# A change to a kernel

A Trainium2 kernel in raw Bass. Each change is traced through the code before it is run; then its result is given, and at the end why.

## The inputs

From the reference program:

~~~python
D_MODEL = 1024
BATCH = 1
SEQ = 512
DEPTH = 2
GRID_W = 64
CTX_LEN = 256
D_MIX = D_MODEL
GROUP_W = D_MIX // 4
HEAD_DIM = 64
NA_HEADS = GROUP_W // HEAD_DIM
NA_WIN_ROWS = 8
NA_WIN_COLS = 16
CONV_CH = GROUP_W
CONV_K = 31
GQA_Q_HEADS = GROUP_W // HEAD_DIM
GQA_KV_HEADS = GQA_Q_HEADS // 2
DIFF_HEADS = 4
DIFF_QK_DIM = GROUP_W // (2 * DIFF_HEADS)
DIFF_V_DIM = 2 * DIFF_QK_DIM
N_EXPERTS = 16
D_EXPERT = D_MODEL
EC_CAPACITY_FACTOR = 2
Q_BLOCK = 128
ROPE_BASE = 10000.0
EPS = 1e-6
IN_SPLITS = (
    NA_HEADS * HEAD_DIM, NA_HEADS * HEAD_DIM, NA_HEADS * HEAD_DIM,
    2 * CONV_CH,
    GQA_Q_HEADS * HEAD_DIM, GQA_KV_HEADS * HEAD_DIM, GQA_KV_HEADS * HEAD_DIM,
    2 * DIFF_HEADS * DIFF_QK_DIM, 2 * DIFF_HEADS * DIFF_QK_DIM, DIFF_HEADS * DIFF_V_DIM,
)
D_IN = sum(IN_SPLITS)
IN_OFFSETS = tuple(int(v) for v in np.cumsum(IN_SPLITS)[:-1])
kernel_name = "hybrid_parallel_group_diffusion_block"
~~~

The reference program's inputs, by name, type and shape:

~~~text
x: float32 [1, 512, 1024]
c: float32 [1, 1024]
ctx: float32 [1, 256, 1024]
c_ctx: float32 [1024]
norm1_g: float32 [2, 1024]
w_mod: float32 [2, 1024, 6144]
b_mod: float32 [2, 6144]
w_in: float32 [2, 1024, 2560]
na_rpb: float32 [2, 4, 15, 31]
conv_dw_w: float32 [2, 31, 256]
conv_dw_b: float32 [2, 256]
conv_ln_g: float32 [2, 256]
conv_ln_b: float32 [2, 256]
conv_pw_w: float32 [2, 256, 256]
conv_pw_b: float32 [2, 256]
gqa_qn_g: float32 [2, 64]
gqa_kn_g: float32 [2, 64]
diff_lq1: float32 [2, 32]
diff_lk1: float32 [2, 32]
diff_lq2: float32 [2, 32]
diff_lk2: float32 [2, 32]
diff_norm_g: float32 [2, 64]
w_out: float32 [2, 1024, 1024]
norm2_g: float32 [2, 1024]
w_router: float32 [2, 1024, 16]
w_gate: float32 [2, 16, 1024, 1024]
w_up: float32 [2, 16, 1024, 1024]
w_down: float32 [2, 16, 1024, 1024]
final_g: float32 [1024]
~~~

## The kernel

This version passes the check below. Parts that the changes do not touch are left out, as marked.

~~~python
from contextlib import ExitStack
import math
import numpy as np
import concourse.bass as bass
from concourse import mybir
F32 = mybir.dt.float32
ALU = mybir.AluOpType
ACT = mybir.ActivationFunctionType
AX = mybir.AxisListType
P = 128
D = 1024
KD = D // P
LAT, CTX = 512, 256
TOK = LAT + CTX
TL, TC = LAT // P, CTX // P
LAYERS = 2
GRID_W, ROWS = 64, LAT // 64
# ... lines 18 to 22 left out
E = 16
# ... lines 24 to 26 left out
BLK = 512
MOD_BLOCKS = 6 * D // BLK
IN_BLOCKS = 5
OUT_BLOCKS = D // BLK
# ... lines 31 to 33 left out
SMALL = {}
# ... lines 35 to 38 left out
    SMALL[_name] = (_at, _at + _n)
    _at += _n
SMALL_N = _at
# ... lines 42 to 57 left out
TAB_AT = ACC_AT + max(2 * ACCW, TOK + 2 * LAT)
TA_AT = TAB_AT + 4 * LAT
TB_AT = TA_AT + TOK
BIAS_DR = 14
BT_AT = WORK_AT
EX_AT = BT_AT + 4 * BIAS_DR * GRID_W
PT_AT = EX_AT + 3 * TOK
# ... lines 65 to 87 left out
def program(nc, a, out):
    ctx = ExitStack()
    with ctx:
# ... lines 91 to 96 left out
        small = sb("small", [P, LAYERS, SMALL_N])
# ... lines 98 to 100 left out
        cond_w = sb("cond_w", [P, KD, 32])
        mod = sb("mod", [P, LAYERS, 48, 2])
# ... lines 103 to 110 left out
        ps = ctx.enter_context(nc.psum_tensor("ps", [P, 8, 512], F32))
        route = nc.dram_tensor("route", [E, 2, TOK], F32, kind="Internal").ap()
        def view(at, *shape, parts=P):
            n = int(np.prod(shape))
            v = arena[0:parts, at:at + n]
            if len(shape) == 2:
                v = v.rearrange("p (a b) -> p a b", b=shape[1])
            if len(shape) == 3:
                v = v.rearrange("p (a b c) -> p a b c", b=shape[1], c=shape[2])
            return v
        def sm(l, name):
            lo, hi = SMALL[name]
            return small[:, l, lo:hi]
        def cst(name, parts=P):
            lo, hi = CONST[name]
            return const[0:parts, lo:hi]
# ... lines 127 to 137 left out
        rope_tmp = [view(ACC_AT + TOK + i * LAT, LAT) for i in range(2)]
        bt = view(BT_AT, 4, BIAS_DR * GRID_W)
        ex = view(EX_AT, 3, TOK)
        pt = view(PT_AT, TOK)
        qst = view(QST_AT, 16, P)
        pw = view(PW_AT, 2, 256)
        otok = view(OT_AT, TOK)
        utok = view(UTOK_AT, 6, D)
        gl, gc = view(GL_AT, TL, P), view(GC_AT, TC, 64)
        s_lat, s_ctx = view(SL_AT, LAT), view(SC_AT, CTX)
        yl, yc = view(YL_AT, D), view(YC_AT, D)
# ... lines 149 to 155 stand in the diff
        he = [view(HE_AT + i * KD * 64, KD, 64) for i in range(3)]
        h_tok = [view(HTOK_AT + i * 512, 512) for i in range(3)]
        filled = [ctx.enter_context(nc.semaphore(f"filled{s}")) for s in range(RING)]
        used = [ctx.enter_context(nc.semaphore(f"used{s}")) for s in range(RING)]
        names = ("loaded x_loaded stored cond_tanh cond_done mod_mm mod_cp mod_pk mod_ev self0 gain_done lam_dot lam_exp fin_mm fin_sq "
                 "fin_root fin_rinv fin_out").split()
        sig = {n: ctx.enter_context(nc.semaphore(n)) for n in names}
        SINCE = {}
        for names_, n_ in (("n1_sq n1_mm n1_pre n1_u n2_sq n2_mm n2_pre n2_u o_mm o_ev", 8), ("t_mm t_ev", 15),
                           ("v_mm v_ev", 18), ("z_done c_sq c_lin c_tanh c_pw c_out dn_sq dn_mm dn_root dn_done", 2),
# ... lines 166 to 171 left out
        def since(n, l):
            return l * SINCE[n]
# ... lines 174 to 176 left out
        ATTN = {"q_st": (10, 10), "s_mm": (16, 16), "s_max": (16, 16), "s_exp": (16, 16), "p_diff": (4, 4), "t_mm": (24, 12),
                "t_dve": (12, 12), "t_act": (12, 0), "o_mm": (12, 12), "o_ev": (12, 12), "y_mm": (2, 2), "y_ev": (2, 2),
# ... lines 179 to 183 left out
        for l in range(LAYERS):
            for n in per_layer:
                sig[n, l] = ctx.enter_context(nc.semaphore(f"{n}_{l}"))
# ... lines 187 to 216 stand in the diff
            return TOK if (l == 0 or kind == "k") else LAT
        HN = [(4, "q"), (5, "q"), (6, "k")]
# ... lines 219 to 240 left out
        def _(sp):
            sp.dma_start(cond[:], a["cond"]).then_inc(sig["loaded"], 16)
            sp.dma_start(const[:], a["const"]).then_inc(sig["loaded"], 16)
            sp.dma_start(small[:], a["small"]).then_inc(sig["loaded"], 16)
            def fill(n, src):
                s = n % RING
# ... lines 247 to 270 stand in the diff
            for k in range(KD):
                sp.wait_ge(sig["fin_out"], k + 1)
                sp.dma_start(out[:, k, :], u[:, k, 0:LAT]).then_inc(sig["stored"], 16)
            sp.wait_ge(sig["stored"], 16 * KD)
        @block.tensor
        def _(pe):
            def ready(n, p3=None):
                s = n % RING
                v = 16 * (n // RING + 1)
                pe.wait_ge(filled[s], v if p3 is None else p3 * 48 + v)
                return ring[:, s, :, :]
            def release(held, p3=0):
                if held:
# ... lines 284 to 315 stand in the diff
                    for t0, n, c in parts:
                        mm = pe.matmul(ps[:, c, 0:n], cst("ones_d"), ex[:, k % 2, t0:t0 + n],
                                       start=k == 0, stop=k == KD - 1)
                    mm.then_inc(sig[which + "_mm", l], 1)
            pe.wait_ge(sig["loaded"], 48)
            for l in range(LAYERS):
# ... lines 322 to 339 stand in the diff
                        kind, _, ct, _ = T_TILES[step[1]]
                        if nt >= 2:
                            pe.wait_ge(sig["t_ev", l], since("t_ev", l) + nt - 1)
                        b = 2 * (nt % 2)
                        halves = [(0, LAT, b)] + ([(LAT, CTX, b + 1)] if t_width(l, kind) > LAT else [])
                        for k in range(KD):
                            for t0, n, bb in halves:
                                mm = pe.matmul(ps[:, bb, 0:n], w[:, k, P * ct:P * ct + P], u[:, k, t0:t0 + n],
# ... lines 348 to 355 stand in the diff
                        if nv >= 2:
                            pe.wait_ge(sig["v_ev", l], since("v_ev", l) + nv - 1)
                        for k in range(KD):
                            if nv == 0:
                                pe.wait_ge(sig["n1_u", l], since("n1_u", l) + k + 1)
                            mm = pe.matmul(ps[:, 4 + nv % 2, 0:cn], u[:, k, P * t:P * t + P],
# ... lines 362 to 369 stand in the diff
                            for t0, n, c in pc:
                                s0 = t0 + (2 * HALO if c else 0)
                                mm = pe.matmul(ps[:, 6 + c, 0:n], cst("ones_c"), acc[:, j, s0:s0 + n],
                                               start=j == 0, stop=j == 1)
                        mm.then_inc(sig["c_mean", l], 1)
                    elif what == "c_var":
                        pe.wait_ge(sig["c_sq", l], since("c_sq", l) + 2)
                        for j in range(2):
                            for t0, n, c in pc:
                                mm = pe.matmul(ps[:, 6 + c, 0:n], cst("ones_c"), tmp[j][:, t0:t0 + n],
# ... lines 380 to 394 left out
                    elif what == "hn":
                        pe.wait_ge(sig["t_ev", l], since("t_ev", l) + len(T_TILES))
                        pe.wait_ge(sig["c_out", l], since("c_out", l) + 2)
                        for i, (tile, g) in enumerate(HN):
                            pe.wait_ge(sig["hn_sq", l], since("hn_sq", l) + i + 1)
                            wd = t_width(l, g)
                            for t0, n, c in parts_of(0)[:1 if wd == LAT else 2]:
                                mm = pe.matmul(ps[:, (0, 2, 6)[i] + c, 0:n], cst("ones_h"), hn_tmp[i][:, t0:t0 + n],
                                               start=True, stop=True)
                            mm.then_inc(sig["hn_mm", l], 1)
                    elif what == "rope":
                        i = step[1]
# ... lines 407 to 410 left out
                            pe.wait_ge(sig["rp_done", l], since("rp_done", l) + i - 1)
                        if i >= 4:
# ... lines 413 to 423 stand in the diff
                for kind in kinds(l):
                    s, s0 = at_sem, attn_since(l, kind)
# ... lines 426 to 429 left out
                    def outputs_transposed(it):
                        pe.wait_ge(s["o_ev"], s0["o_ev"] + it * 12 + 12)
                        for x in range(6):
                            mm = pe.transpose(ps[:, 6 + x // 4, P * (x % 4):P * (x % 4) + P],
                                              otok[:, P * x:P * x + P], cst("ident"))
                            if x in (3, 5):
                                mm.then_inc(s["y_mm"], 1)
                    def tile(it, first):
# ... lines 438 to 448 left out
                        for i in range(12):
# ... lines 450 to 460 left out
                            for x, kt in enumerate(ktiles):
                                if i and x == 4:
                                    pe.wait_ge(s["o_ev"], it * 12 + (s0["o_ev"] + i))
                                mm = pe.transpose(ps[:, 6 + x // 4, P * (x % 4):P * (x % 4) + P],
                                                  src[:, P * x:P * x + P], cst("ident"))
                                if x in (3, len(ktiles) - 1):
                                    mm.then_inc(s["t_mm"], 1)
# ... lines 468 to 473 left out
                            if i and not lat:
                                pe.wait_ge(s["o_ev"], it * 12 + (s0["o_ev"] + i))
# ... lines 476 to 479 left out
                            mm.then_inc(s["o_mm"], 1)
# ... lines 481 to 487 left out
                wp = parts_of(0)[:2 - l]
                for i in range(2):
                    pe.wait_ge(sig["dn_sq", l], since("dn_sq", l) + i + 1)
                    for t0, n, c in wp:
                        mm = pe.matmul(ps[:, 2 * i + c, 0:n], cst("ones_h"), ex[:, i, t0:t0 + n], start=True, stop=True)
# ... lines 493 to 516 stand in the diff
                for k in range(KD):
                    pe.wait_ge(sig["n2_u", l], since("n2_u", l) + k + 1)
                    for g in range(nt // 2):
                        mm = pe.matmul(ps[32 * g:32 * g + 32, 2, 0:256], wr[:, E * k:E * k + 32],
                                       u[:, k, 256 * g:256 * g + 256], start=k == 0, stop=k == KD - 1,
                                       tile_position=(0, 32 * g))
                mm.then_inc(sig["r_grp", l], 1)
                pe.wait_ge(sig["r_cpy", l], since("r_cpy", l) + 1)
                for x in range(2):
                    mm = pe.transpose(ps[:, 3, P * x:P * x + 16 * nt], rt[0:16 * nt, P * x:P * x + P],
                                      cst("ident", 16 * nt)[:, 0:16 * nt])
                mm.then_inc(sig["r_mm", l], 1)
                pe.wait_ge(sig["o_ev", l], since("o_ev", l) + 8)
                for x in range(2 * nt):
                    if x >= 2:
                        pe.wait_ge(sig["ut_ev", l], since("ut_ev", l) + x - 1)
                    for y in range(4):
                        mm = pe.transpose(ps[:, 4 + x % 2, P * y:P * y + P],
                                          u[:, 4 * (x % 2) + y, P * (x // 2):P * (x // 2) + P], cst("ident"))
                    mm.then_inc(sig["ut_mm", l], 1)
                pe.wait_ge(sig["r_aff", l], since("r_aff", l) + 1)
                for t in range(nt):
# ... lines 539 to 545 stand in the diff
                mm.then_inc(sig["r_ptr", l], 1)
                both = l == 0
                XW = 192 if both else P
                pe.wait_ge(sig["ut_ev", l], since("ut_ev", l) + 2 * nt)
                pe.wait_ge(sig["mod_ev"], 2 * MOD_BLOCKS)
                xe = [view(XE_AT + i * KD * 192, KD, XW) for i in range(2)]
# ... lines 552 to 569 left out
                def block_products(i, bank, cols, stationary, w):
                    for k in range(KD):
                        for c in range(2):
# ... lines 573 to 576 left out
                            for e in range(2):
                                g = 32 * (2 * c + e)
                                mm = pe.matmul(ps[g:g + 32, bank, cols:cols + 256], stationary(k, 2 + e),
                                               w[e][:, k, 256 * c:256 * c + 256], start=k == 0, stop=k == KD - 1,
                                               tile_position=(0, g))
                        if k == 1:
                            while held:
                                release(held.pop(0))
                    return mm
                pe.wait_ge(sig["e_clear", l], 1)
                gather(0, 0)
                with pe.Fori(0, PAIRS // 2) as pp:
# ... lines 589 to 595 stand in the diff
                            x0 = (0, 128, 64, 96)[i] if both else 64 * i
                            return xe[buf][:, k, x0:x0 + (64 if i < 2 else 32)]
                        def hidden(k, i):
                            return he[i][:, k, :] if i < 2 else he[2][:, k, 32 * (i - 2):32 * (i - 2) + 32]
                        def transpose_h(i):
                            pe.wait_ge(sig["e_h", l], pp * (2 * NI) + NI * half_p + i + 1)
                            for q in range(4):
                                mm = pe.transpose(ps[:, 2 * i, P * q:P * q + P], h_tok[i][:, P * q:P * q + P], cst("ident"))
                            mm.then_inc(sig["e_ht"], 1)
                        for x in range(4):
                            half, gu = x // 2, x % 2
                            w = []
                            for e in range(2):
# ... lines 609 to 612 left out
                                if not both:
                                    held = [(n, sig["e_gu", l], pp * 16 + 8 * half_p + 2 * x + e + 1)]
                            if x == 3:
                                transpose_h(0)
                            if both:
# ... lines 618 to 621 left out
                                held = [(n0 + 2 * x + e, sig["e_cgu"], pp * 8 + 4 * half_p + x + 1) for e in range(2)]
                        dn = 0
                        for dh in range(2):
                            w = []
                            for i in range(NI):
# ... lines 627 to 634 left out
                                if i == 2:
                                    held = [(n0 + 8 + 2 * dh + e, sig["e_dn", l], count) for e in range(2)]
                                elif not both:
                                    held = [(n, sig["e_dn", l], count)]
# ... lines 639 to 660 left out
        def _(act):
            act.wait_ge(sig["loaded"], 48)
            act.activation(cond_t[:], cond[:], ACT.Tanh, scale=0.5).then_inc(sig["cond_tanh"], 1)
            def norm(which, l, parts):
                for k in range(KD):
                    if k >= 2:
                        act.wait_ge(sig[which + "_mm", l], since(which + "_mm", l) + k - 1)
                    if which == "n2":
                        act.wait_ge(sig["o_ev", l], since("o_ev", l) + k + 1)
# ... lines 670 to 674 left out
                act.activation(ex[:, 2, 0:t1], bank2(0, t1), ACT.Sqrt, bias=cst("eps")).then_inc(sig[which + "_root", l], 1)
# ... lines 676 to 682 left out
            for l in range(LAYERS):
                if l == 0:
                    act.wait_ge(sig["x_loaded"], 16)
                    act.wait_ge(sig["lam_dot"], 2 * LAYERS)
# ... lines 687 to 689 left out
                nt = nv = 0
                pc = parts_of(0)[:2 - l]
                wc = pc[-1][0] + pc[-1][1]
                for step in P_STEPS:
                    what = step[0]
                    if what == "t":
# ... lines 696 to 698 left out
                        act.wait_ge(sig["t_mm", l], since("t_mm", l) + nt + 1)
# ... lines 700 to 708 left out
                    elif what == "v":
                        _, _, cn, v0 = V_COLS[step[1]]
                        act.wait_ge(sig["v_mm", l], since("v_mm", l) + nv + 1)
# ... lines 712 to 721 left out
                    elif what == "c_var":
                        act.wait_ge(sig["c_var", l], since("c_var", l) + 1)
                        act.activation(tmp[2][:, 0:wc], bank2(6, wc), ACT.Sqrt,
                                       bias=cst("eps")).then_inc(sig["c_root", l], 1)
# ... lines 726 to 732 left out
                    elif what == "c_pw":
                        co = step[1]
                        act.wait_ge(sig["c_pw", l], since("c_pw", l) + co + 1)
                        act.activation(conv_y[:, co, 0:wc], bank2(6, wc), ACT.Identity, scale=0.5,
                                       bias=sm(l, "pw_b")[:, co:co + 1]).then_inc(sig["c_out", l], 1)
# ... lines 738 to 741 left out
                    elif what == "hn":
                        for i, (tile, g) in enumerate(HN):
                            wd = t_width(l, g)
                            act.wait_ge(sig["hn_mm", l], since("hn_mm", l) + i + 1)
                            act.activation(hn_tmp[i][:, 0:wd], bank2((0, 2, 6)[i], wd), ACT.Sqrt,
                                           bias=cst("eps")).then_inc(sig["hn_root", l], 1)
                act.wait_ge(sig["v_mm", l], since("v_mm", l) + nv)
                act.activation(u[:, 2:4, 0:wc], conv_y[:, :, 0:wc], ACT.Copy).then_inc(sig["c_y", l], 1)
                for kind in kinds(l):
# ... lines 751 to 761 left out
                    def tile(it, first):
                        def exp(j):
# ... lines 764 to 772 left out
                        for i in range(12):
                            if lat:
                                act.wait_ge(s["t_mm"], it * 24 + (s0["t_mm"] + 2 * i + 2))
# ... lines 776 to 786 left out
                for i in range(2):
                    act.wait_ge(sig["dn_mm", l], since("dn_mm", l) + i + 1)
                    act.activation(ex[:, i, 0:wc], bank2(2 * i, wc), ACT.Sqrt, bias=cst("eps")).then_inc(sig["dn_root", l], 1)
                act.wait_ge(sig["dn_done", l], since("dn_done", l) + 2)
                norm("n2", l, parts_of(l, True))
                nt = TL + (TC if l == 0 else 0)
                act.wait_ge(sig["r_cp", l], since("r_cp", l) + 1)
                act.activation(lg[:, 0:nt, :], lg[:, 0:nt, :], ACT.Exp).then_inc(sig["r_exp", l], 1)
# ... lines 795 to 799 left out
                act.activation(afft[:, 0:P * nt], psf[0:E, 0:P * nt], ACT.Copy, scale=0.5).then_inc(sig["r_afft", l], 1)
# ... lines 801 to 809 left out
                act.wait_ge(sig["ut_ev", l], since("ut_ev", l) + 2 * nt)
# ... lines 811 to 850 left out
            for k in range(KD):
                act.wait_ge(sig["e_acc", LAYERS - 1], 8 * (PAIRS - 1) + k + 1)
# ... lines 853 to 856 left out
            act.activation(ex[:, 2, 0:LAT], ps[:, 0, :], ACT.Sqrt, bias=cst("eps")).then_inc(sig["fin_root"], 1)
        @block.vector
        def _(dve):
            selfs = {}
            def link(ins, key):
                selfs[key] = selfs.get(key, 0) + 1
                ins.then_inc(sig[key], 1)
                dve.wait_ge(sig[key], selfs[key])
            dve.wait_ge(sig["loaded"], 48)
            for l in range(LAYERS):
                lv = sm(l, "lam").rearrange("p (a b) -> p a b", b=DQ)
                for i in range(2):
                    dve.tensor_tensor_reduce(ex[:, i, 0:DQ], lv[:, 2 * i, :], lv[:, 2 * i + 1, :], 1.0, 0.0, ALU.mult,
                                             ALU.add, lam[:, 2 * l + i:2 * l + i + 1]).then_inc(sig["lam_dot"], 1)
                    dve.wait_ge(sig["lam_dot"], 2 * l + i + 1)
            dve.wait_ge(sig["cond_tanh"], 1)
            link(dve.scalar_tensor_tensor(cond[:], cond_t[:], 1.0, cond[:], ALU.add, ALU.mult), "self0")
            link(dve.tensor_scalar(cond[:], cond[:], 0.5, None, ALU.mult), "self0")
            dve.tensor_copy(cond_w[:, :, :].rearrange("p k (r c) -> p k r c", c=2),
                            cond[:].unsqueeze(2).to_broadcast([P, KD, 16, 2])).then_inc(sig["cond_done"], 1)
            dve.wait_ge(sig["lam_exp"], 1)
            for l in range(LAYERS):
# ... lines 879 to 894 stand in the diff
                                         ALU.mult).then_inc(sig["gain_done"], 1)
                dve.wait_ge(sig["gain_done"], 2 * l + i + 1)
# ... lines 897 to 904 left out
                                                        ex[:, 2, t0:t0 + n], ALU.mult, ALU.mult)
                    last.then_inc(sig[which + "_pre", l], 1)
# ... lines 907 to 913 stand in the diff
                    make_gain(l, 1)
# ... lines 915 to 920 stand in the diff
                    dve.wait_ge(sig["t_ev", l], since("t_ev", l) + place("t", 6 + j) + 1)
                    for t0, n, c in pc:
                        z0 = t0 + HALO + (2 * HALO if c else 0)
                        last = dve.scalar_tensor_tensor(z[:, j, z0:z0 + n], th[:, j, t0:t0 + n], 1.0, a_raw[:, j, t0:t0 + n],
                                                        ALU.add, ALU.mult)
                    last.then_inc(sig["z_done", l], 1)
                n = ACCW if l == 0 else LAT
                taps = sm(l, "taps").rearrange("p (j t) -> p j t", t=TAPS)
                dve.wait_ge(sig["z_done", l], since("z_done", l) + 2)
                for j in range(2):
                    dve.tensor_scalar(acc[:, j, 0:n], z[:, j, 0:n], taps[:, j, 0:1], sm(l, "dw_b")[:, j:j + 1], ALU.mult,
                                      ALU.add).then_inc(sig["tap", l], 1)
                with dve.Fori(1, TAPS) as i:
                    for j in range(2):
                        dve.wait_ge(sig["tap", l], i * 2 + j - 1)
                        dve.scalar_tensor_tensor(acc[:, j, 0:n], z[:, j, bass.ds(i, n)], taps[:, j, bass.ds(i, 1)],
                                                 acc[:, j, 0:n], ALU.mult, ALU.add).then_inc(sig["tap", l], 1)
# ... lines 938 to 971 left out
                for i, (tile, _, tb) in enumerate(ROPE):
# ... lines 973 to 975 left out
                    link(dve.tensor_tensor(qk[:, tile, 0:LAT], qk[:, tile, 0:LAT], tab[:, tb, :], ALU.mult), me)
                    dve.wait_ge(sig["rp_done", l], since("rp_done", l) + i + 1)
# ... lines 978 to 984 stand in the diff
                    s, s0 = at_sem, attn_since(l, kind)
                    lat = kind == "lat"
                    k0, kn, trips = (0, TOK, TL) if lat else (LAT, CTX, TC)
                    SELF = (4 if lat else 0) + 12 + 8
                    def tile(it):
# ... lines 990 to 1008 left out
                        def difference(i):
                            j1 = last_score[i]
                            j0 = j1 - 1
                            dve.wait_ge(s["s_exp"], it * 16 + (s0["s_exp"] + j1 + 1))
# ... lines 1013 to 1020 left out
                        for i in range(12):
                            n = LAT if lat else CTX
                            dve.wait_ge(s["t_mm"], it * (24 if lat else 12) + (s0["t_mm"] + (2 if lat else 1) * i + 1))
# ... lines 1024 to 1031 left out
                            dve.wait_ge(s["o_mm"], it * 12 + (s0["o_mm"] + i + 1))
                            o0 = HD * (i % 2)
                            dve.tensor_scalar(otok[:, HD * i:HD * i + HD], ps[:, 7, o0:o0 + HD], rsum[:, j:j + 1], None,
                                              ALU.mult).then_inc(s["o_ev"], 1)
# ... lines 1036 to 1043 left out
                wc = TOK if l == 0 else LAT
                for i in range(2):
                    dve.wait_ge(sig["dn_root", l], since("dn_root", l) + i + 1)
# ... lines 1047 to 1053 stand in the diff
                                                        mod[:, l, 16 + i, c:c + 1], h[:, i, t0:t0 + n], ALU.mult, ALU.add)
                    last.then_inc(sig["o_ev", l], 1)
                dve.wait_ge(sig["o_ev", l], since("o_ev", l) + 8)
                norm("n2", l, parts_of(l, True))
                nt = TL + (TC if l == 0 else 0)
                dve.wait_ge(sig["r_grp", l], since("r_grp", l) + 1)
                dve.tensor_copy(rt[0:16 * nt, :], ps[0:16 * nt, 2, 0:256]).then_inc(sig["r_cpy", l], 1)
                dve.wait_ge(sig["r_mm", l], since("r_mm", l) + 1)
                lgv = lg[:, 0:nt, :]
# ... lines 1063 to 1075 left out
                wt = P * nt
# ... lines 1077 to 1083 left out
                for t0, n, cap in groups:
                    link(dve.tensor_tensor_scan(cum[:, t0:t0 + n], wrk[:, t0:t0 + n], wrk[:, t0:t0 + n], 0.0, ALU.add,
                                                ALU.max), me)
# ... lines 1087 to 1093 stand in the diff
                dve.wait_ge(sig["r_ptr", l], since("r_ptr", l) + 1)
                link(dve.tensor_copy(ptok[:, 0:nt, 0:E], ps[:, 3, 0:E * nt].rearrange("p (t e) -> p t e", e=E)), me)
                def one_hot(cnt, off):
                    dve.wait_ge(sig["e_xmm", l], cnt * 8)
                    last = dve.tensor_tensor(gl[:, :, :].rearrange("p t (e j) -> p t e j", j=64),
                                             cst("iota").unsqueeze(1).unsqueeze(1).to_broadcast([P, TL, 2, 64]),
                                             ptok[:, 0:TL, bass.ds(off, 2)].unsqueeze(3).to_broadcast([P, TL, 2, 64]),
                                             ALU.is_equal)
                    if both:
                        last = dve.tensor_tensor(gc[:, :, :].rearrange("p t (e j) -> p t e j", j=32),
                                                 cst("iota")[:, 0:32].unsqueeze(1).unsqueeze(1).to_broadcast([P, TC, 2, 32]),
# ... lines 1105 to 1145 left out
        def _(pool):
            for l in range(LAYERS):
# ... lines 1148 to 1156 left out
                for kind in kinds(l):
# ... lines 1158 to 1168 left out
                    if kind == "lat":
                        pool.wait_ge(sig["bias_ld", l], since("bias_ld", l) + 16)
                        btv = bt[:, :, :].rearrange("p h (m w) -> p (h m) w", w=GRID_W)
                        pool.tensor_tensor(btv, btv, cst("mask").unsqueeze(1).to_broadcast([P, 4 * BIAS_DR, GRID_W]),
                                           ALU.add).then_inc(sig["bias_done", l], 1)
# ... lines 1174 to 1177 left out
                nt = TL + (TC if l == 0 else 0)
# ... lines 1179 to 1182 left out
                pool.dma_start(route[:, 0, 0:P * nt], pos[:, 0:P * nt]).then_inc(sig["r_store", l], 16)
                pool.dma_start(route[:, 1, 0:P * nt], afft[:, 0:P * nt]).then_inc(sig["r_store", l], 16)
# ... lines 1185 to 1229 left out
def kernel(x, c, ctx, c_ctx, norm1_g, w_mod, b_mod, w_in, na_rpb, conv_dw_w, conv_dw_b, conv_ln_g, conv_ln_b,
# ... lines 1231 to 1234 left out
    L = LAYERS
# ... lines 1236 to 1245 left out
    small = np.zeros((P, L, SMALL_N), np.float32)
# ... lines 1247 to 1292 left out
~~~

## The check

Each version is built for the chip and then run in the instruction-level simulator with its race detector on. The run must end, and the outputs must be finite and agree with the reference within bounds. A version can fail by a data race, a semaphore race, a deadlock, NaN or inf, wrong values, a read of memory that it has not written, or a refusal by the build. The simulator fills memory that was never written with NaN and refuses most reads of bytes that still belong to an earlier tile.

## Change 1, to the kernel above

~~~diff
--- before.py
+++ after.py
@@ -149,7 +149,8 @@
         pbl, pbc = view(PBL_AT, 2, LAT), view(PBC_AT, 2, CTX)
         ptok = view(PTOK_AT, 6, E + 2)
         rt = view(CUM_AT, 256)
-        mod_tok = [view(EX_AT + i * 256, 256) for i in range(2)]
+        MOD_TOK = {"": [view(EX_AT + i * 256, 256) for i in range(2)], "in": [view(TA_AT, 256), view(TB_AT, 256)],
+                   "out": [view(PT_AT + i * 256, 256) for i in range(2)]}
         lg = view(LG_AT, 6, E)
         afft, wrk = view(AFFT_AT, TOK, parts=E), view(WRK_AT, TOK, parts=E)
         cum, pos = view(CUM_AT, TOK, parts=E), view(POS_AT, TOK, parts=E)
@@ -187,30 +188,40 @@
         def parts_of(l, second=False):
             both = [(0, LAT, 0), (LAT, CTX, 1)]
             return both[:1] if (l and second) else both
-        at = {"mod0a": 0}
-        at["in0"] = at["mod0a"] + 4
-        at["mod0b"] = at["in0"] + IN_BLOCKS
-        at["out0"] = at["mod0b"] + MOD_BLOCKS - 4
-        at["mod1"] = at["out0"] + OUT_BLOCKS
-        at["exp0"] = at["mod1"] + MOD_BLOCKS
-        at["in1"] = at["exp0"] + 6 * E
-        at["out1"] = at["in1"] + IN_BLOCKS
-        at["exp1"] = at["out1"] + OUT_BLOCKS
+        IN_ORDER = (1, 2, 0, 3, 4)
+        STREAM = [("mod", m) for m in range(4)] + [("in", 0, 0)] + [("mod", m) for m in (4, 5, 6)]
+        STREAM += [("in", 0, 1)] + [("mod", m) for m in (7, 8, 9)] + [("in", 0, b) for b in (2, 3, 4)]
+        STREAM += [("mod", m) for m in (10, 11)]
+        STREAM += [("out", 0, 0)] + [("mod", m) for m in (12, 13, 14)] + [("out", 0, 1)]
+        STREAM += [("mod", m) for m in range(15, 2 * MOD_BLOCKS)]
+        STREAMS = [STREAM, [("in", 1, b) for b in range(IN_BLOCKS)] + [("out", 1, b) for b in range(OUT_BLOCKS)]]
+        at, n_at = {}, 0
+        for l in range(LAYERS):
+            for key in STREAMS[l]:
+                at[key] = n_at
+                n_at += 1
+            at["exp", l] = n_at
+            n_at += 6 * E
         T_TILES = [("nq", 0, 0, 0), ("nq", 0, 1, 1), ("k", 0, 2, 2), ("k", 0, 3, 3),
                    ("a", 1, 2, 0), ("a", 1, 3, 1), ("g", 2, 0, 0), ("g", 2, 1, 1),
                    ("q", 2, 2, 4), ("q", 2, 3, 5), ("k", 3, 0, 6),
                    ("dq", 3, 2, 7), ("dq", 3, 3, 8), ("k", 4, 0, 9), ("k", 4, 1, 10)]
         V_COLS = [(1, 0, 256, 0), (3, 128, 128, 256), (4, 256, 256, 384)]
-        IN_ORDER = (1, 2, 0, 3, 4)
         def values(i):
             return [("v", i, t) for t in range(TL + TC)]
-        P_STEPS = [("blk", 0)] + values(0) + [("t", 4), ("t", 5)]
-        P_STEPS += [("blk", 1)] + [("t", i) for i in (6, 7, 8, 9)]
+        v = values(0)
+        P_STEPS = [("blk", 0), v[0], v[1], ("mod", 4), v[2], ("pick", 4), v[3], ("mod", 5), v[4], ("pick", 5), v[5],
+                   ("mod", 6), ("t", 4), ("pick", 6), ("t", 5)]
+        P_STEPS += [("blk", 1), ("mod", 7), ("mod", 8), ("t", 6), ("pick", 7), ("pick", 8), ("mod", 9), ("t", 7),
+                    ("pick", 9), ("t", 8), ("t", 9)]
         P_STEPS += [("blk", 2)] + [("t", i) for i in (0, 1, 2, 3)]
         P_STEPS += [("blk", 3), ("t", 10), ("c_mean",)] + values(1)[:3] + [("c_sq",)] + values(1)[3:5] + [("c_var",)]
         P_STEPS += values(1)[5:] + [("t", 11), ("c_tanh",), ("t", 12), ("c_pw", 0)]
         P_STEPS += [("blk", 4), ("t", 13), ("c_pw", 1), ("hn_sq",), ("t", 14), values(2)[0], ("hn",)]
         P_STEPS += [x for i, v in enumerate(values(2)[1:]) for x in (v, ("rope", i))] + [("rope", 5), ("rope", 6)]
+        OUT_STEPS = [[("g", 0), ("mod", 12), ("g", 1), ("pick", 12), ("mod", 13), ("g", 2), ("pick", 13), ("mod", 14),
+                      ("g", 3), ("pick", 14), ("g", 4), ("mod", 15), ("g", 5), ("pick", 15), ("mod", 16), ("g", 6),
+                      ("pick", 16), ("mod", 17), ("g", 7), ("pick", 17)], [("g", i) for i in range(KD)]]
         def place(kind, i):
             return max(n for n, x in enumerate([x for x in P_STEPS if x[0] == kind]) if x[1] == i)
         def t_width(l, kind):
@@ -247,24 +258,18 @@
                 if n >= RING:
                     sp.wait_ge(used[s], n // RING)
                 sp.dma_start(ring[:, s, :, :], src).then_inc(filled[s], 16)
+            sp.dma_start(h[:], a["x"]).then_inc(sig["x_loaded"], 16)
             for l in range(LAYERS):
-                if l == 0:
-                    sp.dma_start(h[:], a["x"]).then_inc(sig["x_loaded"], 16)
-                    for j in range(4):
-                        fill(at["mod0a"] + j, a["w_mod"][0, j])
-                for j in range(IN_BLOCKS):
-                    fill(at[f"in{l}"] + j, a["w_in"][l, IN_ORDER[j]])
-                if l == 0:
-                    for j in range(MOD_BLOCKS - 4):
-                        fill(at["mod0b"] + j, a["w_mod"][0, 4 + j])
-                for j in range(OUT_BLOCKS):
-                    fill(at[f"out{l}"] + j, a["w_out"][l, j])
-                if l == 0:
-                    for j in range(MOD_BLOCKS):
-                        fill(at["mod1"] + j, a["w_mod"][1, j])
+                for key in STREAMS[l]:
+                    if key[0] == "mod":
+                        fill(at[key], a["w_mod"][key[1] // MOD_BLOCKS, key[1] % MOD_BLOCKS])
+                    elif key[0] == "in":
+                        fill(at[key], a["w_in"][l, IN_ORDER[key[2]]])
+                    else:
+                        fill(at[key], a["w_out"][l, key[2]])
                 with sp.Fori(0, PAIRS) as p:
                     for j in range(12):
-                        n = at[f"exp{l}"] + j
+                        n = at["exp", l] + j
                         s = n % RING
                         sp.wait_ge(used[s], p * 3 + n // RING)
                         sp.dma_start(ring[:, s, :, :], a["w_exp"][l, p, j]).then_inc(filled[s], 16)
@@ -284,32 +289,36 @@
                     n, sem, count = held
                     pe.wait_ge(sem, count)
                     pe.sem_inc(used[n % RING], 1)
-            def modulation(l, j0, j1, n0):
-                def pick(j):
-                    pe.wait_ge(sig["mod_cp"], l * MOD_BLOCKS + j + 1)
-                    for x in range(2):
-                        mm = pe.matmul(ps[:, 6 + j % 2, 256 + 4 * x:260 + 4 * x], mod_tok[j % 2][:, P * x:P * x + P],
-                                       cst("pick"), start=True, stop=True)
-                    mm.then_inc(sig["mod_pk"], 1)
-                held = None
-                for j in range(j0, j1):
-                    w = ready(n0 + j - j0)
-                    m = l * MOD_BLOCKS + j
-                    if m >= 2:
-                        pe.wait_ge(sig["mod_ev"], m - 1)
-                    for k in range(KD):
-                        for c in range(2):
-                            g = 2 * c + k % 2
-                            mm = pe.matmul(ps[32 * g:32 * g + 32, 6 + j % 2, 0:256], cond_w[:, k, :],
-                                           w[:, k, 256 * c:256 * c + 256], start=k < 2, stop=k >= KD - 2,
-                                           tile_position=(0, 32 * g))
-                    mm.then_inc(sig["mod_mm"], 1)
-                    if j > j0:
-                        pick(j - 1)
-                    release(held)
-                    held = (n0 + j - j0, sig["mod_mm"], m + 1)
-                release(held)
-                pick(j1 - 1)
+            owed = []
+            def pay():
+                while owed:
+                    release(owed.pop(0))
+            def mod_products(m, bank):
+                w = ready(at["mod", m])
+                if m >= 2:
+                    pe.wait_ge(sig["mod_ev"], m - 1)
+                for k in range(KD):
+                    for c in range(2):
+                        g = 2 * c + k % 2
+                        mm = pe.matmul(ps[32 * g:32 * g + 32, bank + m % 2, 0:256], cond_w[:, k, :],
+                                       w[:, k, 256 * c:256 * c + 256], start=k < 2, stop=k >= KD - 2,
+                                       tile_position=(0, 32 * g))
+                mm.then_inc(sig["mod_mm"], 1)
+                pay()
+                owed.append((at["mod", m], sig["mod_mm"], m + 1))
+            def mod_pick(m, bank, place=""):
+                pe.wait_ge(sig["mod_cp"], m + 1)
+                for x in range(2):
+                    mm = pe.matmul(ps[:, bank + m % 2, 256 + 4 * x:260 + 4 * x], MOD_TOK[place][m % 2][:, P * x:P * x + P],
+                                   cst("pick"), start=True, stop=True)
+                mm.then_inc(sig["mod_pk"], 1)
+            def modulation(ms):
+                for m in ms:
+                    mod_products(m, 6)
+                    if m > ms[0]:
+                        mod_pick(m - 1, 6)
+                pay()
+                mod_pick(ms[-1], 6)
             def norm_sum(which, l, parts, ks=range(KD)):
                 for k in ks:
                     pe.wait_ge(sig[which + "_sq", l], since(which + "_sq", l) + k + 1)
@@ -322,18 +331,19 @@
                 norm_sum("n1", l, parts_of(l))
                 if l == 0:
                     pe.wait_ge(sig["cond_done"], 1)
-                    modulation(0, 0, 4, at["mod0a"])
+                    modulation(range(4))
                 else:
                     pe.wait_ge(sig["e_acc", 0], 8 * PAIRS)
                 nt = nv = 0
                 pc = parts_of(0)[:2 - l]
-                held = now = None
+                now = None
                 for step in P_STEPS:
                     what = step[0]
                     if what == "blk":
                         blk = step[1]
-                        held = now
-                        w = ready(at[f"in{l}"] + blk)
+                        if now:
+                            owed.append(now)
+                        w = ready(at["in", l, blk])
                         if blk == 0:
                             pe.wait_ge(sig["n1_root", l], since("n1_root", l) + 1)
                     elif what == "t":
@@ -348,8 +358,8 @@
                                                start=k == 0, stop=k == KD - 1)
                         mm.then_inc(sig["t_mm", l], 1)
                         nt += 1
-                        release(held)
-                        held, now = None, (at[f"in{l}"] + blk, sig["t_mm", l], since("t_mm", l) + nt)
+                        pay()
+                        now = (at["in", l, blk], sig["t_mm", l], since("t_mm", l) + nt)
                     elif what == "v":
                         _, c0, cn, _ = V_COLS[step[1]]
                         t = step[2]
@@ -362,8 +372,12 @@
                                            w[:, k, c0:c0 + cn], start=k == 0, stop=k == KD - 1)
                         mm.then_inc(sig["v_mm", l], 1)
                         nv += 1
-                        release(held)
-                        held, now = None, (at[f"in{l}"] + blk, sig["v_mm", l], since("v_mm", l) + nv)
+                        pay()
+                        now = (at["in", l, blk], sig["v_mm", l], since("v_mm", l) + nv)
+                    elif what == "mod" and l == 0:
+                        mod_products(step[1], 6)
+                    elif what == "pick" and l == 0:
+                        mod_pick(step[1], 6, "in")
                     elif what == "c_mean":
                         pe.wait_ge(sig["tap", l], 2 * TAPS)
                         for j in range(2):
@@ -413,11 +427,12 @@
                             pe.wait_ge(sig["hn_done", l], since("hn_done", l) + i - 3)
                         pe.matmul(ps[:, 2 * (i % 2), :], cst(perm), qk[:, tile, 0:LAT], start=True,
                                   stop=True).then_inc(sig["rp_mm", l], 1)
+                pay()
                 release(now)
                 pe.wait_ge(sig["hn_root", l], since("hn_root", l) + 3)
                 pe.wait_ge(sig["v_ev", l], since("v_ev", l) + nv)
                 if l == 0:
-                    modulation(0, 4, MOD_BLOCKS, at["mod0b"])
+                    modulation(range(10, 12))
                 pe.wait_ge(sig["rp_add", l], since("rp_add", l) + 7)
                 if l == 0:
                     pe.wait_ge(sig["mod_ev"], MOD_BLOCKS)
@@ -493,24 +508,29 @@
                     mm.then_inc(sig["dn_mm", l], 1)
                 pe.wait_ge(sig["dn_done", l], since("dn_done", l) + 2)
                 pe.wait_ge(sig["c_y", l], since("c_y", l) + 1)
-                held = None
-                for blk in range(OUT_BLOCKS):
-                    w = ready(at[f"out{l}"] + blk)
-                    for ct in range(4):
-                        i = 4 * blk + ct
-                        if i >= 2:
-                            pe.wait_ge(sig["o_ev", l], since("o_ev", l) + i - 1)
-                        for k in range(KD):
-                            for t0, n, c in wp:
-                                mm = pe.matmul(ps[:, 4 + 2 * (i % 2) + c, 0:n], w[:, k, P * ct:P * ct + P],
-                                               u[:, k, t0:t0 + n], start=k == 0, stop=k == KD - 1)
-                        mm.then_inc(sig["o_mm", l], 1)
-                        release(held)
-                        held = None
-                        if i >= 2:
-                            norm_sum("n2", l, wp, [i - 2])
-                    held = (at[f"out{l}"] + blk, sig["o_mm", l], since("o_mm", l) + 4 * blk + 4)
-                release(held)
+                for what, i in OUT_STEPS[l]:
+                    if what == "mod":
+                        mod_products(i, 2)
+                        continue
+                    if what == "pick":
+                        mod_pick(i, 2, "out")
+                        continue
+                    blk, ct = i // 4, i % 4
+                    if ct == 0:
+                        w = ready(at["out", l, blk])
+                    if i >= 2:
+                        pe.wait_ge(sig["o_ev", l], since("o_ev", l) + i - 1)
+                    for k in range(KD):
+                        for t0, n, c in wp:
+                            mm = pe.matmul(ps[:, 4 + 2 * (i % 2) + c, 0:n], w[:, k, P * ct:P * ct + P],
+                                           u[:, k, t0:t0 + n], start=k == 0, stop=k == KD - 1)
+                    mm.then_inc(sig["o_mm", l], 1)
+                    pay()
+                    if ct == 3:
+                        owed.append((at["out", l, blk], sig["o_mm", l], since("o_mm", l) + i + 1))
+                    if i >= 2:
+                        norm_sum("n2", l, wp, [i - 2])
+                pay()
                 norm_sum("n2", l, wp, [KD - 2, KD - 1])
                 nt = TL + (TC if l == 0 else 0)
                 wr = small[:, l, SMALL["router"][0]:SMALL["b_mod"][1]]
@@ -539,7 +559,7 @@
                     mm = pe.transpose(ps[0:E, t // 4, P * (t % 4):P * (t % 4) + P], lg[:, t, :], cst("ident"))
                 mm.then_inc(sig["r_tr", l], 1)
                 if l == 0:
-                    modulation(1, 0, MOD_BLOCKS, at["mod1"])
+                    modulation(range(18, 24))
                 pe.wait_ge(sig["r_pos", l], since("r_pos", l) + 1)
                 for t in range(nt):
                     mm = pe.transpose(ps[:, 3, E * t:E * t + E], pos[:, P * t:P * t + P], cst("ident", E)[:, 0:E])
@@ -589,7 +609,7 @@
                     for half_p in range(2):
                         buf = half_p
                         pe.wait_ge(sig["e_xev", l], pp * 16 + (half_p + 1) * 8)
-                        n0 = at[f"exp{l}"] + 12 * half_p
+                        n0 = at["exp", l] + 12 * half_p
                         held = []
                         ht0 = pp * (2 * NI) + (l * 3 * PAIRS + NI * half_p)
                         def tokens(k, i):
@@ -879,16 +899,21 @@
                 link(dve.tensor_tensor(lam[:, 2 * l:2 * l + 1], lam[:, 2 * l + 1:2 * l + 2], lam[:, 2 * l:2 * l + 1],
                                        ALU.subtract), "self0")
                 link(dve.tensor_scalar(lam[:, 2 * l:2 * l + 1], lam[:, 2 * l:2 * l + 1], -LAM_INIT[l], None, ALU.add), "self0")
-            def modulation(l, j0, j1):
-                bm = sm(l, "b_mod").rearrange("p (b c) -> p b c", c=2)
-                for j in range(j0, j1):
-                    dve.wait_ge(sig["mod_mm"], l * MOD_BLOCKS + j + 1)
-                    dve.tensor_copy(mod_tok[j % 2], ps[:, 6 + j % 2, 0:256]).then_inc(sig["mod_cp"], 1)
-                    dve.wait_ge(sig["mod_pk"], l * MOD_BLOCKS + j + 1)
-                    dve.tensor_tensor(mod[:, l, 4 * j:4 * j + 4, :].rearrange("p (c x) d -> p x c d", x=2),
-                                      ps[:, 6 + j % 2, 256:264].rearrange("p (x c d) -> p x c d", x=2, c=2),
-                                      bm[:, 4 * j:4 * j + 4, :].rearrange("p (c x) d -> p x c d", x=2),
-                                      ALU.add).then_inc(sig["mod_ev"], 1)
+            bm = small[:, :, SMALL["b_mod"][0]:SMALL["b_mod"][1]].rearrange("p l (b c) -> p l b c", c=2)
+            def mod_copy(m, bank, place=""):
+                dve.wait_ge(sig["mod_mm"], m + 1)
+                dve.tensor_copy(MOD_TOK[place][m % 2], ps[:, bank + m % 2, 0:256]).then_inc(sig["mod_cp"], 1)
+            def mod_add(m, bank):
+                l, j = m // MOD_BLOCKS, m % MOD_BLOCKS
+                dve.wait_ge(sig["mod_pk"], m + 1)
+                dve.tensor_tensor(mod[:, l, 4 * j:4 * j + 4, :].rearrange("p (c x) d -> p x c d", x=2),
+                                  ps[:, bank + m % 2, 256:264].rearrange("p (x c d) -> p x c d", x=2, c=2),
+                                  bm[:, l, 4 * j:4 * j + 4, :].rearrange("p (c x) d -> p x c d", x=2),
+                                  ALU.add).then_inc(sig["mod_ev"], 1)
+            def modulation(ms):
+                for m in ms:
+                    mod_copy(m, 6)
+                    mod_add(m, 6)
             def make_gain(l, i):
                 g = sm(l, ("norm1", "norm2")[i]).rearrange("p (k c) -> p k c", c=2)
                 dve.scalar_tensor_tensor(gain[:, i, :, :], mod[:, l, 24 * i + 8:24 * i + 16, :], 1.0, g, ALU.add,
@@ -907,7 +932,7 @@
             for l in range(LAYERS):
                 me = ("self", l)
                 if l == 0:
-                    modulation(0, 0, 4)
+                    modulation(range(4))
                     dve.wait_ge(sig["mod_ev"], 4)
                 make_gain(l, 0)
                 if l:
@@ -915,6 +940,13 @@
                 norm("n1", l, parts_of(l))
                 link(dve.tensor_scalar(qn_s[:, 0:1], sm(l, "qn"), HD ** -0.5, None, ALU.mult), me)
                 link(dve.tensor_scalar(qn_s[:, 1:2], sm(l, "dn"), 1.0 - LAM_INIT[l], None, ALU.mult), me)
+                if l == 0:
+                    steps = [x for x in P_STEPS if x[0] in ("mod", "pick")]
+                    for what, m in steps:
+                        if what == "mod":
+                            mod_copy(m, 6, "in")
+                        else:
+                            mod_add(m, 6)
                 pc = parts_of(0)[:2 - l]
                 dve.wait_ge(sig["z_zero", l], since("z_zero", l) + 1)
                 for j in range(2):
@@ -978,7 +1010,7 @@
                     dve.tensor_tensor(qk[:, tile, 0:LAT], qk[:, tile, 0:LAT], t, ALU.add).then_inc(sig["rp_add", l], 1)
                     dve.wait_ge(sig["rp_add", l], since("rp_add", l) + i + 1)
                 if l == 0:
-                    modulation(0, 4, MOD_BLOCKS)
+                    modulation(range(10, 12))
                     dve.wait_ge(sig["mod_ev"], MOD_BLOCKS)
                     make_gain(0, 1)
                 for kind in kinds(l):
@@ -1047,7 +1079,13 @@
                     link(dve.reciprocal(ex[:, i, 0:wc], ex[:, i, 0:wc]), me)
                     dve.scalar_tensor_tensor(u[:, 6 + i, 0:wc], u[:, 6 + i, 0:wc], qn_s[:, 1:2], ex[:, i, 0:wc], ALU.mult,
                                              ALU.mult).then_inc(sig["dn_done", l], 1)
-                for i in range(8):
+                for what, i in OUT_STEPS[l]:
+                    if what == "mod":
+                        mod_copy(i, 2, "out")
+                        continue
+                    if what == "pick":
+                        mod_add(i, 2)
+                        continue
                     dve.wait_ge(sig["o_mm", l], since("o_mm", l) + i + 1)
                     for t0, n, c in parts_of(0)[:2 - l]:
                         last = dve.scalar_tensor_tensor(h[:, i, t0:t0 + n], ps[:, 4 + 2 * (i % 2) + c, 0:n],
@@ -1087,7 +1125,7 @@
                 link(dve.tensor_tensor(pos[:, 0:wt], cum[:, 0:wt], wrk[:, 0:wt], ALU.mult), me)
                 dve.tensor_scalar(pos[:, 0:wt], pos[:, 0:wt], -1.0, None, ALU.add).then_inc(sig["r_pos", l], 1)
                 if l == 0:
-                    modulation(1, 0, MOD_BLOCKS)
+                    modulation(range(18, 24))
                     dve.wait_ge(sig["mod_ev"], 2 * MOD_BLOCKS)
                 both = l == 0
                 dve.wait_ge(sig["e_clear", l], 1)
~~~

### Trace

1. The hunks in order.
 - Hunk 1: `mod_tok` becomes `MOD_TOK`, with three pairs of 256-column views, at EX_AT, at TA_AT/TB_AT and at PT_AT.
 - Hunk 2: `at` is rebuilt from `STREAMS`. `P_STEPS` gains `mod`/`pick` entries for blocks 4 to 9, and `OUT_STEPS` is new, with blocks 12 to 17.
 - Hunk 3: the SP fills follow `STREAMS[l]`, touching ring slots, `filled` and `used`.
 - Hunk 4: the PE modulation is split into `mod_products`, `mod_pick` and an `owed` list paid by `pay()`. It touches banks 6/7 or 2/3 and `mod_mm`, `mod_pk`.
 - Hunks 5 to 7: the PE projection loop. `held` is replaced by `owed`, with mod steps between tiles.
 - Hunk 8: the tail of that loop, `pay(); release(now)`, and `modulation(range(10, 12))`.
 - Hunk 9: the PE output projection is driven by `OUT_STEPS`, with mods on banks 2/3.
 - Hunks 10 and 11: `modulation(range(18, 24))` and the index `at["exp", l]`.
 - Hunks 12 to 17: the DVE side, `mod_copy`/`mod_add`, in the matching places.

2. Ring size. The definition of `RING` is left out, but the expert loop fixes it. Twelve fills are made per trip of `p`, and the wait grows by three per trip: `sp.wait_ge(used[s], p * 3 + n // RING)`. The PE side adds `p3 * 48`, which is 3 fills of 16. So 12 / RING = 3 and RING = 4.

3. Slots under the new `STREAM`, as (fill number, slot):
 - mod0–3 are 0–3 on slots 0–3; in0 is 4 on slot 0.
 - mod4, 5, 6 are 5, 6, 7 on slots 1, 2, 3; in1 is 8 on slot 0.
 - mod7, 8, 9 are 9, 10, 11 on slots 1, 2, 3; in2 is 12 on slot 0.
 - in3 and in4 are 13 and 14 on slots 1 and 2; mod10 is 15 on slot 3, mod11 is 16 on slot 0.
 - out0 is 17 on slot 1; mod12, 13, 14 are 18, 19, 20 on slots 2, 3, 0; out1 is 21 on slot 1.
 - mod15 to mod23 are 22 to 30, and the layer-0 experts begin at 31.
 The old sum is 4 + 5 + 8 + 2 + 12 = 31, so the expert base is unchanged.

4. Does PE consume in fill order? `P_STEPS` takes blk 0, mods 4, 5, 6, blk 1, mods 7, 8, 9, then blks 2, 3, 4. After that come mods 10 and 11. `OUT_STEPS[0]` takes g0 (out0), mods 12, 13, 14, g4 (out1), mods 15, 16, 17, and `range(18, 24)` ends it. That equals `STREAM`, so order alone closes without fault.

5. Do the first fills go through? `modulation(range(4))` calls `mod_products` for 0 to 3. Each call pays the previous debt, and the last `pay()` releases mod3. So `used[0..3]` reach 1, and fills 4 to 7 pass `used[s] >= 1`. In blk 0, `ready(4)` waits `filled[0] >= 32`, which is met.

6. Does slot 0 come free for in1? SP reaches fill 8 and executes `sp.wait_ge(used[s], n // RING)`, that is `used[0] >= 2`. The increments of `used[0]` so far can only be the releases of fill 0 and fill 4. Fill 4 is in0.

7. Where is fill 4 released? During blk 0 every `t` or `v` step sets `now = (at["in", l, blk], ...)`. The debts that `pay()` settles in those steps are only mods 4, 5 and 6. `now` itself is not in `owed`. At the last step, `("t", 5)`, `pay()` finds nothing owed, since `("t", 4)` already paid mod6, and `now` = (4, t_mm, 2).

8. Then `("blk", 1)` runs:
 `if now: owed.append(now)`
 `w = ready(at["in", l, blk])`
 `ready(8)` issues `pe.wait_ge(filled[s], v)` with s = 0 and v = 16 * (8 // 4 + 1) = 48. `filled[0]` holds 32 from fills 0 and 4. The third 16 comes only from fill 8. The debt for fill 4 has been put on the Python list, but its `pe.sem_inc(used[n % RING], 1)` is emitted by the next `pay()`. That call is in `mod_products(7)`, after `ready(at["mod", 7])` and the matmuls, so later in PE's program than the wait on `filled[0]`.

9. Can anything else free it? `used` is raised only by `release`, in PE's stream, among the printed lines; left-out PE lines stand in `c_*` and attention parts, outside the steps of blk 0 and 1. PE waits for `filled[0] >= 48`, SP waits for `used[0] >= 2`, and each needs the other to advance. Before the change in0 and in1 were fills 4 and 5 on slots 0 and 1, so reading the next block before releasing the last one was harmless. Three mods between two blocks place them exactly four apart, which is one full ring.

10. The same pattern further on. In2 (fill 12, slot 0) needs the release of in1 (fill 8), again appended just before `ready(12)`. In the output projection, out0 and out1 are fills 17 and 21, both on slot 1. At g3 the code calls `pay()` and then appends out0's debt. `("pick", 14)` pays nothing, and g4 calls `ready(21)` before its own `pay()`. These would block as well, were they reached.

11. PSUM for the new in-loop mods. Banks 6 and 7 take columns 0:256 and 256:264. The `t` tiles use banks 0 to 3 and the `v` steps use 4 + nv % 2. Within one bank, the pick on PE waits `mod_cp`, which follows the DVE copy, and the products of m wait `mod_ev >= m - 1`, so block m - 2 has been read out. The PSUM reuse closes there. In the output projection banks 2 and 3 follow `dn_done`, and `g` tiles use 4 to 7.

12. Counts on DVE. `mod_copy` and `mod_add` follow the same list as PE: copy 7, copy 8, add 7, add 8, copy 9, add 9. PE's `mod_products(9)` needs `mod_ev >= 8`, met by add 7, which needs `mod_pk >= 8`, issued before it. No cycle arises from these pairs. Whether the TA/TB views are busy at that time depends partly on left-out Pool and ACT lines, and PT_AT + 512 stays inside TOK = 768 columns.

13. Weighing. The PE–SP cycle at `("blk", 1)` of layer 0 does not depend on timing, since it follows from two in-order streams and RING = 4. It comes before the output-projection instance, and before any result is stored. Nothing traced in the earlier part (mods 0 to 6, blk 0) raises another fault. The forecast is a hang: PE waiting on `filled[0]` for in1, SP waiting on `used[0]` for in0's release.

Verdict before the run: it deadlocks (chance of passing: 3 in 100).

### Result

The version deadlocked.

~~~text
DeadlockException: Deadlock detected!
simulate(): machine quiescent with 23 timeline(s) still parked — deadlock:
  core 0 I-5837: parked on SemWait { wait: SyncWait { sync_type: semaphore, id: 136, ant_name: Some("t_mm"), wait_mode: sem_ge_imm, wait_value: Some(3), wait_reg: None }, receive_overhead_ns: 8 }
  core 0 I-608: parked on SemWait { wait: SyncWait { sync_type: semaphore, id: 100, ant_name: Some("filled0"), wait_mode: sem_ge_imm, wait_value: Some(48), wait_reg: None }, receive_overhead_ns: 12 }
  core 0 I-69: parked on SemWait { wait: SyncWait { sync_type: semaphore, id: 104, ant_name: Some("used0"), wait_mode: sem_ge_imm, wait_value: Some(2), wait_reg: None }, receive_overhead_ns: 0 }
[cut]
~~~

## Trying a fix

Step 8 found it: I-608 is parked on `filled0` at 48, the `ready` of fill 8, and I-69 on `used0` at 2. I-5837 waits for `t_mm` 3, behind them. Step 10's `ready(21)` shares the slip. Both places need the debt paid before `ready`.

~~~diff
--- before.py
+++ after.py
@@ -344,4 +344,5 @@
                         if now:
                             owed.append(now)
+                            pay()
                         w = ready(at["in", l, blk])
                         if blk == 0:
@@ -518,4 +519,5 @@
                     blk, ct = i // 4, i % 4
                     if ct == 0:
+                        pay()
                         w = ready(at["out", l, blk])
                     if i >= 2:
~~~

Fills 8, 12 and 21 now find fills 4, 8 and 17 released, and each early release waits only for matmuls already issued on PE. All other slots were already paid four fills later. No count changes, since each debt is still paid once. The remaining risk is what the deadlock hid: left-out users of the TA/TB and PT columns that could race with the new `MOD_TOK` views. The printed waits order the visible users, so a pass is likely. Chance of passing: 80 in 100.

The patched version passed the check.

The run confirms that the waits for fills 8, 12 and 21 now clear and that no further fault stops the check; it was not repeated on a chip. The patch cures the fault. It gives up an overlap: PE waits for the last block's products before it issues the next block's, also at blocks 3 and 4 and throughout layer 1, where the ring distance did not ask for it. The two `pay()` lines were not run separately.

## Why change 1 failed

A ring of four slots asks that a slot's release stand in PE's program ahead of the wait for the fill four later. That follows from the two in-order streams in the code. Before the change consecutive blocks were one fill apart, which hid the late release. A chip would hang too (not run): the Trainium skill's page on hangs names an unsatisfiable set of semaphore waits.

The trace in hindsight. The forecast of a hang was right, and steps 6 to 8 decided it; they hold. Step 9 places the left-out PE lines in the `c_*` and attention parts only; some also stand in the rope and expert parts, but all come after blocks 0 and 1. Step 2 inferred the ring size, since the `RING` line is left out; the two printed waits agree with 4. Step 10's further instances follow from the code but were not reached in the failing run. Step 12 left the TA/TB views open on left-out lines; the patched version keeps those views and passed the simulator with its race detector on.

To carry over. When other fills are interleaved into a ring stream, check that a buffer whose release is emitted only after the wait for a later fill lies fewer than ring-size fills before it; recording the debt in a Python list emits nothing.
